# A change to a kernel

A Trainium2 kernel in raw Bass. Each change is traced through the code before it is run; then its result is given, and at the end why.

## The inputs

From the reference program:

~~~python
D_MODEL = 2048
BATCH = 1
SEQ = 256
DEPTH = 2
DEC_BATCH = 8
DEC_SEQ = 8
PAST_LEN = 2048
PAGE_SIZE = 128
N_EVEN = (DEPTH + 1) // 2
N_ODD = DEPTH // 2
NORM_EPS = 1e-5
NEG_INF = -1e30
SSD_INNER = D_MODEL
SSD_HEADDIM = 64
SSD_HEADS = SSD_INNER // SSD_HEADDIM
SSD_GROUPS = 4
SSD_STATE = 128
SSD_CONV = 4
SSD_CHUNK = 128
CONV_CH = SSD_INNER + 2 * SSD_GROUPS * SSD_STATE
SC_DIM = D_MODEL
SC_WIDTH = 3
EV_SPLITS = [SSD_INNER, CONV_CH, SSD_HEADS, SC_DIM, SC_DIM, SC_DIM, SC_DIM]
EV_IN = sum(EV_SPLITS)
EV_MIX = SSD_INNER + SC_DIM
ATT_HEADS = 16
KV_HEADS = 4
HEAD_DIM = 128
Q_PER_KV = ATT_HEADS // KV_HEADS
ATT_Q = ATT_HEADS * HEAD_DIM
ATT_KV = KV_HEADS * HEAD_DIM
ATT_IN = 2 * ATT_Q + 2 * ATT_KV
MOBA_BLOCK = 256
MOBA_TOPK = 3
MOBA_QCHUNK = 16
PAGES_PER_BLOCK = MOBA_BLOCK // PAGE_SIZE
N_MEM = 256
CA_HEADS = 4
CA_HEAD_DIM = 128
CA_W = CA_HEADS * CA_HEAD_DIM
kernel_name = 'hybrid_ssd_shortconv_moba_memxattn_step'
~~~

The reference program's inputs, by name, type and shape:

~~~text
x_prompt: float32 [1, 256, 2048]
x_sample: float32 [8, 8, 2048]
mem_prompt: float32 [1, 256, 2048]
cache_k: float32 [1, 160, 128, 4, 128]
cache_v: float32 [1, 160, 128, 4, 128]
page_table: int32 [8, 16]
state_conv: float32 [1, 8, 3, 3072]
state_ssm: float32 [1, 8, 32, 64, 128]
state_sc: float32 [1, 8, 2, 2048]
cache_mem_k: float32 [2, 8, 256, 4, 128]
cache_mem_v: float32 [2, 8, 256, 4, 128]
norm_mix_w: float32 [2, 2048]
norm_cross_w: float32 [2, 2048]
norm_mem_w: float32 [2, 2048]
final_norm_w: float32 [2048]
ev_w_in: float32 [1, 2048, 13344]
ev_conv_w: float32 [1, 4, 3072]
ev_conv_b: float32 [1, 3072]
ev_dt_bias: float32 [1, 32]
ev_a_log: float32 [1, 32]
ev_d_skip: float32 [1, 32]
ev_norm_w: float32 [1, 2048]
ev_sc_w: float32 [1, 3, 2048]
ev_w_out: float32 [1, 4096, 2048]
od_w_in: float32 [1, 2048, 5120]
od_w_out: float32 [1, 2048, 2048]
ca_w_q: float32 [2, 2048, 1024]
ca_w_kv: float32 [2, 2048, 1024]
ca_w_out: float32 [2, 512, 2048]
~~~

## The kernel

This version passes the check below. Parts that the changes do not touch are left out, as marked.

~~~python
from contextlib import ExitStack, contextmanager
import numpy as np
import concourse.bass as bass
from concourse import mybir
F32 = mybir.dt.float32
F32R = mybir.dt.float32r
I32 = mybir.dt.int32
ACT = mybir.ActivationFunctionType
ALU = mybir.AluOpType
AX = mybir.AxisListType
ds = bass.ds
D = 2048
KC = D // 128
# ... lines 14 to 34 left out
VA_MIX, VA_CROSS, VA_FIN, VA_EV, VA_MEM, VA_N = 0, 32, 64, 80, 96, 128
# ... lines 36 to 44 left out
    same = (np.arange(64)[:, None] // TS) == (np.arange(64)[None, :] // TS)
# ... lines 46 to 71 left out
class Trunk:
    def __init__(self, nc, d):
        self.nc, self.d = nc, d
        self.src, self.through = [], []
        self.tile_bank, self.prior = [], []
        self.held = []
    def sems(self, label, names):
        made = {n: self.nc.alloc_semaphore(name=f"{label}_{n}") for n in names}
        self.held.append(made)
        return made
    def retire(self, keep):
        gone = [m for m in self.held if all(m is not k for k in keep)]
        self.held = list(keep)
        self.nc.clear_and_free_semaphores([x for m in gone for x in m.values()])
    def at(self, name, kb, shape, dtype=F32):
# ... lines 87 to 101 left out
class Proj:
    def __init__(self, e, srcs, cols=128, ntok=T, banks=(0, 1, 2, 3)):
        self.e, self.ntok, self.slots = e, ntok, len(srcs)
        self.tps = cols // 128
        self.kch = KC // self.tps
        self.slot0, self.tile0 = len(e.src), len(e.tile_bank)
        self.tiles = self.slots * self.tps
        for i, s in enumerate(srcs):
            e.src.append((s, cols))
            e.through.append(self.tile0 + (i + 1) * self.tps)
        for t in range(self.tiles):
            b = banks[t % len(banks)]
            e.prior.append(max([i for i, x in enumerate(e.tile_bank) if x == b], default=None))
            e.tile_bank.append(b)
    def bank(self, t):
        return self.e.bank[self.e.tile_bank[self.tile0 + t]]
    def parts(self, pe, t, rhs, ready=None):
# ... lines 119 to 125 left out
        if e.prior[g] is not None:
# ... lines 127 to 147 left out
    def begin(self, pe, tiles, ks, rhs):
        e, n = self.e, self.slot0 + tiles[0] // self.tps
        pe.wait_ge(e.w_hi, n + 1)
        for t in tiles:
            if e.prior[self.tile0 + t] is not None:
# ... lines 153 to 162 left out
    def end(self, pe, tiles, ks, rhs):
        e = self.e
        for t in tiles:
            (hi, lo), out = self.halves(t), self.bank(t)[:, 0:self.ntok]
            for k in ks:
                for w, x in ((hi, rhs(k)[0]), (hi, rhs(k)[1]), (lo, rhs(k)[0])):
                    m = e.nc.tensor.matmul(out, w[:, k, :], x, start=False, stop=k == ks[-1] and w is lo, skip_group_check=True)
# ... lines 170 to 172 left out
class MemProj:
    def __init__(self, e, w):
        self.e = e
        self.slot0 = self.tile0 = len(e.tile_bank)
        wv = w.rearrange("(c p) n -> p c n", p=128)
        for i in range(8):
            half, g = divmod(i, 4)
            e.src.append((wv[:, 4 * g:4 * g + 4, 512 * half:512 * half + 512], 512))
            e.through.append(self.tile0 + i + 1)
            e.prior.append(None)
            e.tile_bank.append(2 * half + g % 2)
# ... lines 184 to 207 left out
class Chain:
    def __init__(self, sem):
        self.sem, self.n = sem, 0
# ... lines 211 to 214 left out
    def hold(self, eng, n=None):
        eng.wait_ge(self.sem, self.n if n is None else n)
class Fills:
    def __init__(self, e, s, banks):
        self.e, self.s, self.banks = e, s, banks
        self.items, self.nth, self.count = [], [], {"v": 0, "s": 0}
# ... lines 221 to 245 left out
class Opening:
# ... lines 247 to 250 left out
    def __init__(self, e, kv):
# ... lines 252 to 302 left out
    def pool(self, pool):
        e, s, d, f = self.e, self.s, self.e.d, self.f
        vec = [("norm_mix_w", 0, VA_MIX), ("norm_cross_w", 0, VA_CROSS),
               ("final_norm_w", 0, VA_FIN), ("ev_norm_w", 0, VA_EV),
               ("ev_conv_w", 1, VB_CW), ("ev_conv_b", 1, VB_CB), ("ev_sc_w", 2, 0)]
        for name, t, row in vec:
            a = d[name]
            if len(a.shape) > 1:
                a = a.rearrange("a b -> (a b)" if len(a.shape) == 2 else "a b c -> (a b c)")
            n = a.shape[0] // 128
            pool.dma_start(self.rows[row:row + n, t, :], a.rearrange("(r p) -> r p", p=128)).then_inc(s["rows_in"], 16)
        e.nc.gpsimd.memset(self.xr[TSA:128, 2, :], 0.0).then_inc(s["x_pad"], 1)
        w = d["ev_w_in"][0].rearrange("(c p) n -> p c n", p=128)[:, :, OFF_DT:OFF_DT + SSD_HEADS]
        pool.wait_ge(s["x_in"], 32)
        for i in range(2):
            pool.dma_start(self.wdt[i][:], w[:, KC // 2 * i:KC // 2 * i + KC // 2, :]).then_inc(s["dtw_in"], 16)
        def store(layer, half):
            pool.wait_ge(e.bank_free, self.kv[layer].tile0 + 4 * half + 4)
            pool.dma_start(d[("mem_k_o", "mem_v_o")[half]][layer, 0].rearrange("(t p) h n -> p t (h n)", p=128), self.kvrows[:, half]).then_inc(s["stored"], 16)
        store(0, 0)
        store(0, 1)
        pool.wait_ge(s["mem_lo"], 2 * KC)
        pool.dma_start(self.crows[0:24, :], d["state_conv"][0].rearrange("b j n -> (b j) n")).then_inc(s["conv_in"], 16)
        pool.wait_ge(s["x_lo"], KC)
        pool.dma_start(e.spill, e.xt[:].rearrange("p c t -> p (c t)")).then_inc(s["spilled"], 16)
        store(1, 0)
        pool.wait_ge(e.pe_tile, self.kv[1].tile0 + 8)
        pool.dma_start(self.srows[0:16, :], d["state_sc"][0].rearrange("b j n -> (b j) n")).then_inc(s["sc_in"], 16)
        store(1, 1)
# ... lines 332 to 346 left out
    def tensor(self, pe):
# ... lines 348 to 353 left out
        for i in range(16):
            layer, j = divmod(i, 8)
            if layer == 0 and j < 4:
                pe.wait_ge(s["mem_lo"], 4 * j + 4)
            if layer == 1 and j < 4:
                pe.wait_ge(s["mem_lo"], KC + 4 * j + 4)
            if layer and j % 4 == 0:
                pe.wait_ge(e.bank_free, self.kv[0].tile0 + j + 4)
            self.kv[layer].slot(pe, j, self.mem_split)
# ... lines 363 to 400 left out
    def mem_high(self, act, layer, c):
        e = self.e
        src = self.memt[:, c, :] if layer else e.bank[self.f.banks[self.mem[c // 2] % 3]][:, 256 * (c % 2):256 * (c % 2) + 256]
        e.nc.scalar.activation(self.mem_split[0][:, c, :], src, ACT.Copy,
                               scale=e.va[:, VA_MEM + KC * layer + c:VA_MEM + KC * layer + c + 1]).then_inc(self.s["mem_hi"], 1)
# ... lines 406 to 467 left out
    def mem_low(self, dve, layer, c):
        e, s, i = self.e, self.s, c // 2
        if layer == 0 and i == 0:
            dve.wait_ge(s["mem_hi_v"], c + 1)
        else:
            dve.wait_ge(s["mem_hi"], KC * layer + c - 1)
        if layer == 0 and c % 2 == 0:
            self.f.out_of(dve, self.mem[i])
        e.nc.vector.scalar_tensor_tensor(self.mem_split[1][:, c, :], self.memt[:, c, :], e.va[:, VA_MEM + KC * layer + c:VA_MEM + KC * layer + c + 1],
# ... lines 477 to 482 left out
    def rows_out(self, dve, layer, half):
        e, s = self.e, self.s
        self.kv[layer].done(dve, 4 * half + 3)
        if layer:
# ... lines 487 to 557 left out
class Conv:
    PAD = CW - 1 + TP + NB * (CW - 1 + TS)
    SEMS = ["zeroed", "hist", "step", "conv_done", "silu_done", "tails"]
    def __init__(self, e, p, opening):
        self.e, self.p, self.o = e, p, opening
        self.s = e.sems("conv", self.SEMS)
        self.pad = [e.at(f"conv_pad{i}", 182 + 1.375 * i, [128, self.PAD]) for i in range(2)]
        self.y = [e.at(f"conv_y{i}", 184.75 + 1.375 * i, [128, self.PAD]) for i in range(2)]
        self.chain = Chain(self.s["step"])
# ... lines 567 to 616 left out
class ShortConv:
    PAD = SCW - 1 + TP + NB * (SCW - 1 + TS)
    SEMS = ["zeroed", "hist", "step", "conv_done", "tails", "gate", "made"]
    def __init__(self, e, p, opening):
        self.e, self.p, self.o = e, p, opening
        self.s = e.sems("sc", self.SEMS)
        self.t1 = e.at("sc_c", 182, [128, T])
        self.pad = e.at("sc_pad", 183.25, [128, self.PAD])
        self.y = e.at("sc_y", 184.625, [128, self.PAD])
        self.u = e.at("sc_u", 186, [128, T])
        self.t2 = e.at("sc_gate", 187.25, [128, T])
        self.chain = Chain(self.s["step"])
# ... lines 629 to 706 left out
class Scan:
# ... lines 708 to 714 left out
    def __init__(self, e, opening, conv):
        nc = e.nc
        self.e, self.o, self.conv = e, opening, conv
        self.s = e.sems("scan", self.SEMS)
        ring = e.sems("scan", [f"s0_{k}{i}" for k in ("in", "stored") for i in range(4)])
        self.s0_in, self.s0_stored = [[ring[f"s0_{k}{i}"] for i in range(4)] for k in ("in", "stored")]
        self.chain = Chain(self.s["step"])
        H3 = [128, 3, SSD_HEADS]
        self.a, self.acs, self.dtd = e.at("scan_a", 200.375, H3)[:], e.at("scan_acs", 200.75, H3), e.at("scan_dtd", 201.125, H3)
        self.etot = e.at("scan_etot", 201.5, H3)
        self.etot_hp = e.at("scan_etot_hp", 201.875, [128, KC, NB])
        self.sp3 = e.at("scan_sums3", 202.375, [96, T], F32R)
        self.dhp = e.at("scan_dhp", 203.625, [128, KC])
        self.head = e.at("head_rows", 203.6875, [128, 2, SSD_HEADS])
        self.x, self.u, self.q, self.w = [e.at(f"softplus_{n}", 188 + 0.375 * i, H3) for i, n in enumerate("xuqw")]
        self.dec = e.at("scan_dec", 189.5, H3)
        self.th, self.th2 = e.at("sums_hi", 191, [96, T], F32R), e.at("sums_lo_r", 192.25, [96, T], F32R)
        self.tl = e.at("sums_lo", 193.5, [96, T])
        self.tot8 = e.at("batch_totals", 194.75, [SSD_HEADS, NB])
        self.sel = e.at("sel3", 194.875, [96, SSD_HEADS])
        self.spm, self.onesr = e.at("sums_by_head", 195.5, [96, 8, 128], F32R), e.at("ones_r", 199.5, [96, 128], F32R)
        self.drow = e.at("d_skip_row", 195.125, [128, SSD_HEADS])
        self.mx, self.ce = e.at("scan_mx", 4, [128, 8, 128]), e.at("scan_ce", 8, [128, 8, 128])
        self.s0 = [e.at(f"s0_{i}", 12 + 2 * i, [128, 4, 128]) for i in range(4)]
        self.s0t = [e.at(f"s0t_{i}", 20 + 2 * i, [128, 512]) for i in range(2)]
        self.xr, self.xd = e.at("scan_xr", 174, [128, 512]), e.at("scan_xd", 176, [128, 512])
        self.st, self.pst = e.at("scan_state", 178, [128, 512]), e.at("state_rows", 180, [128, 4, 128])
        self.bmk = e.at("b_masked", 188.5, [TSA, 4, 128])
        self.btok, self.cbm = e.at("scan_btok", 192.5, [128, 128]), e.at("scan_cbm", 193, [128, 128])
# ... lines 744 to 772 left out
    def pool(self, pool):
        s, d = self.s, self.e.d
        pool.wait_ge(self.o.s["spilled"], 16)
        def load(q):
            pool.dma_start(self.s0[q % 4][:], group_rows(d["state_ssm"], self.ORDER[q % NB])[q // NB]).then_inc(self.s0_in[q % 4], 16)
        for q in range(4):
            load(q)
        for g in range(GROUPS):
            pool.wait_ge(s["pst_out"], g + 1)
            pool.dma_start(group_rows(d["ssm_prompt_o"], 0)[g], self.pst[:]).then_inc(s["pst_stored"], 16)
            for i in range(NB):
                q = NB * g + i
                pool.wait_ge(s["new_out"], q + 1)
                pool.dma_start(group_rows(d["ssm_sample_o"], self.ORDER[i])[g], self.s0[q % 4][:]).then_inc(self.s0_stored[q % 4], 16)
                if q + 4 < NB * GROUPS:
                    pool.wait_ge(self.s0_stored[q % 4], 16 * (q // 4 + 1))
                    load(q + 4)
# ... lines 790 to 1110 left out
class Gate:
    SEMS = ["silu", "gated", "first", "squared", "added", "sums", "var", "std", "rstd", "normed", "y_hi", "y_lo", "ysc_hi", "ysc_lo",
            "xt_in", "step"]
    def __init__(self, e, p, scan, sc):
        self.e, self.p, self.scan, self.sc = e, p, scan, sc
        self.s = e.sems("gate", self.SEMS)
        self.rg = e.at("group_r", 144, [128, GROUPS, T])
        self.z = [e.at(f"gate_z{i}", 149 + 1.25 * i, [128, T]) for i in range(2)]
        self.sq = e.at("gate_sq", 151.5, [128, T])
        self.acc = e.at("gate_sums", 152.75, [128, T])
        self.ysc_split = [e.at("ysc_hi", 184, [128, KC, T], F32R), e.at("ysc_lo", 154, [128, KC, T], F32R)]
        self.y_split = [e.at("y_hi", 84, [128, KC, T], F32R), e.at("y_lo", 124, [128, KC, T], F32R)]
    def pool(self, pool):
        e = self.e
        pool.wait_ge(self.scan.s["joined"], 3 * GROUPS)
        pool.wait_ge(self.scan.s["incoming"], NB * GROUPS)
        pool.dma_start(e.xt[:].rearrange("p c t -> p (c t)"), e.spill).then_inc(self.s["xt_in"], 16)
    def scalar(self, act, t):
# ... lines 1129 to 1134 left out
        if t:
# ... lines 1136 to 1143 left out
            else:
                if c % 4 > 1:
                    act.wait_ge(s["added"], c - c // 4 - 1)
                a(self.sq[:], e.xbc(c), ACT.Square).then_inc(s["squared"], 1)
# ... lines 1148 to 1158 left out
    def vector_square(self, dve, c):
# ... lines 1160 to 1164 left out
        dve.wait_ge(s["squared"], n)
        if c % 4 > 1:
            dve.wait_ge(s["added"], n - 1)
        v.tensor_tensor(self.acc[:], self.acc[:], self.sq[:], ALU.add).then_inc(s["added"], 1)
    def vector_ysc(self, dve, c):
        e, s = self.e, self.s
        dve.wait_ge(s["ysc_hi"], c + 1)
        e.nc.vector.tensor_tensor(self.ysc_split[1][:, c, :], e.ysc[:, c, :], self.ysc_split[0][:, c, :].bitcast(F32),
                                  ALU.subtract).then_inc(s["ysc_lo"], 1)
    def sums(self, pe, g):
        e, s = self.e, self.s
        pe.wait_ge(s["added"], 3 * g + 3)
        pe.wait_ge(s["first"], g + 1)
        if g >= 2:
            pe.wait_ge(s["var"], g - 1)
        else:
            pe.wait_ge(self.scan.s["new_out"], NB * GROUPS)
        e.nc.tensor.matmul(e.bank[6 + g % 2][:, 0:T], e.ones, self.acc[:], start=True, stop=True).then_inc(s["sums"], 1)
    def variance(self, dve, g):
        e, s = self.e, self.s
        dve.wait_ge(s["sums"], g + 1)
        e.nc.vector.tensor_scalar(self.rg[:, g, :], e.bank[6 + g % 2][:, 0:T], 1.0 / 512, EPS, ALU.mult, ALU.add).then_inc(s["var"], 1)
    def root(self, act, g):
        s = self.s
        act.wait_ge(s["var"], g + 1)
        self.e.nc.scalar.activation(self.rg[:, g, :], self.rg[:, g, :], ACT.Sqrt).then_inc(s["std"], 1)
    def inverse(self, dve, g):
        s = self.s
        dve.wait_ge(s["std"], g + 1)
        self.e.nc.vector.reciprocal(self.rg[:, g, :], self.rg[:, g, :]).then_inc(s["rstd"], 1)
    def norm(self, dve, c):
        e, s = self.e, self.s
        dve.wait_ge(s["rstd"], c // 4 + 1)
        e.nc.vector.scalar_tensor_tensor(e.xbc(c), e.xbc(c), e.va[:, VA_EV + c:VA_EV + c + 1], self.rg[:, c // 4, :],
                                         ALU.mult, ALU.mult).then_inc(s["normed"], 1)
    def y_high(self, act, c):
        e, s = self.e, self.s
        act.wait_ge(s["normed"], c + 1)
        e.nc.scalar.activation(self.y_split[0][:, c, :], e.xbc(c), ACT.Copy).then_inc(s["y_hi"], 1)
    def y_low(self, dve, c):
        e, s = self.e, self.s
        dve.wait_ge(s["y_hi"], c + 1)
        e.nc.vector.tensor_tensor(self.y_split[1][:, c, :], e.xbc(c), self.y_split[0][:, c, :].bitcast(F32), ALU.subtract).then_inc(s["y_lo"], 1)
    def ysc_rhs(self, k):
        return self.ysc_split[0][:, k, :], self.ysc_split[1][:, k, :]
    def y_rhs(self, k):
        return self.y_split[0][:, k, :], self.y_split[1][:, k, :]
class TailRows:
    SEMS = ["turned", "out_v", "out_s", "stored"]
    def __init__(self, e, scan, conv, sc):
        self.e, self.scan, self.conv, self.sc = e, scan, conv, sc
        self.s = e.sems("tails", self.SEMS)
        self.rows = [e.at(f"tail_rows{i}", 174 + 2 * i, [27, 512]) for i in range(4)]
        self.f = Fills(e, self.s, (3, 4, 5))
        self.count = CCH // 4 + KC // 4
        for i in range(self.count):
            src, c, n = (e.tail, 4 * i, 27) if i < 6 else (e.sctail, 4 * (i - 6), 18)
            self.f.add("s", [(128 * a, src[:, c + a, :], 128, n) for a in range(4)], n, 512, self.rows[i % 4][0:n, :])
    def tensor(self, pe, i):
        if i == 0:
            pe.wait_ge(self.scan.s["pst_out"], GROUPS)
            pe.wait_ge(self.scan.s["s0t"], NB * GROUPS)
            pe.wait_ge(self.conv.s["tails"], CCH)
            pe.wait_ge(self.sc.s["tails"], KC)
        if i < self.count:
            self.f.tensor(pe, i)
    def scalar(self, act, i):
        if i == 0:
            act.wait_ge(self.scan.s["pst_stored"], 16 * GROUPS)
        if i < self.count:
            if i >= 4:
                act.wait_ge(self.s["stored"], 32 * (i - 3))
            self.f.copy(act, i)
    def pool(self, pool):
        d, s = self.e.d, self.s
        for i in range(self.count):
            self.f.out_of(pool, i)
            k = "conv" if i < 6 else "sc"
            cs = slice(512 * i, 512 * i + 512) if i < 6 else slice(512 * (i - 6), 512 * (i - 6) + 512)
            n, per = (3, 24) if i < 6 else (2, 16)
            pool.dma_start(d[f"{k}_prompt_o"][0, 0][:, cs], self.rows[i % 4][0:n, :]).then_inc(s["stored"], 16)
            pool.dma_start(d[f"{k}_sample_o"][0].rearrange("b j n -> (b j) n")[:, cs], self.rows[i % 4][n:n + per, :]).then_inc(s["stored"], 16)
# ... lines 1247 to 1253 stand in the diff
        self.s = e.sems(label, self.SEMS)
        self.sq = [e.at(f"{label}_sq{i}", sq_kb + 1.25 * i, [128, T]) for i in range(2)]
        if wcol is not None:
            self.split = [e.at(f"{label}_x_hi", 104, [128, KC, T], F32R), e.at(f"{label}_x_lo", 184, [128, KC, T], F32R)]
    def vector(self, dve, t):
        e, p = self.e, self.p
        p.done(dve, t)
        e.nc.vector.tensor_tensor(e.xt[:, t, :], e.xt[:, t, :], p.bank(t)[:, 0:T], ALU.add).then_inc(e.bank_free, 1)
    def scalar(self, act, t):
        e, s, a = self.e, self.s, self.e.nc.scalar.activation
        act.wait_ge(e.bank_free, self.p.tile0 + t + 1)
        if self.wcol is not None:
            a(self.split[0][:, t, :], e.xt[:, t, :], ACT.Copy, scale=e.va[:, self.wcol + t:self.wcol + t + 1]).then_inc(s["x_hi"], 1)
        if t >= 3:
            act.wait_ge(s["added"], t - 2)
        a(e.squares if t == 0 else self.sq[t % 2][:], e.xt[:, t, :], ACT.Square).then_inc(s["squared"], 1)
    def vector_split(self, dve, t):
        e, s, v = self.e, self.s, self.e.nc.vector
        if self.wcol is not None:
# ... lines 1273 to 1283 stand in the diff
        pe.wait_ge(self.s["x_lo"], k + 1)
    def norm_tensor(self, pe):
        e, s = self.e, self.s
        pe.wait_ge(s["added"], KC - 1)
        e.nc.tensor.matmul(e.bank[self.bank][:, 0:T], e.ones, e.squares, start=True, stop=True).then_inc(s["sums"], 1)
    def norm_var(self, dve):
        e, s = self.e, self.s
        dve.wait_ge(s["sums"], 1)
        e.nc.vector.tensor_scalar(e.r[:], e.bank[self.bank][:, 0:T], 1.0 / D, EPS, ALU.mult, ALU.add).then_inc(s["var"], 1)
    def norm_scalar(self, act):
        e, s = self.e, self.s
        act.wait_ge(s["var"], 1)
        e.nc.scalar.activation(e.r[:], e.r[:], ACT.Sqrt).then_inc(s["std"], 1)
    def norm_vector(self, dve):
        e, s = self.e, self.s
        dve.wait_ge(s["std"], 1)
        e.nc.vector.reciprocal(e.r[:], e.r[:]).then_inc(s["rstd"], 1)
        dve.wait_ge(s["rstd"], 1)
def program(e, kv, p_xbc, p_sc, p_z, p_evs, p_evy, later_layers):
    nc = e.nc
    o = Opening(e, kv)
    conv = Conv(e, p_xbc, o)
    sc = ShortConv(e, p_sc, o)
    scan = Scan(e, o, conv)
    gate = Gate(e, p_z, scan, sc)
    tails = TailRows(e, scan, conv, sc)
    res_s = Residual(e, "evs", p_evs, 149, normed=False)
    res = Residual(e, "evy", p_evy, 149, VA_CROSS)
    end = p_evy.slot0 + p_evy.slots
    join = e.sems("join", ["cleared", "y_stored"])
    e.y_stored = join["y_stored"]
    late = []
    with nc.Block() as block:
        @block.gpsimd
        def _(pool):
            o.pool(pool)
            scan.pool_early(pool)
            scan.pool(pool)
            gate.pool(pool)
            scan.pool_done(pool)
            tails.pool(pool)
            pool.wait_ge(o.s["stored"], 64)
            pool.wait_ge(e.pe_tile, p_evy.tile0 + 4)
            pool.wait_ge(e.w_hi, p_evy.slot0 + AHEAD + 4)
            pool.wait_ge(e.w_lo, p_evy.slot0 + AHEAD + 4)
            e.retire((res.s, join))
# ... lines 1330 to 1335 stand in the diff
        @block.sync
        def _(sp):
            o.sync(sp)
            for n in range(RAW, end + RAW):
                e.load(sp, n)
            sp.wait_ge(join["cleared"], 1)
            x0.sync(sp)
            moba.sync(sp)
            x1.sync(sp)
            last.sync(sp)
        @block.tensor
        def _(pe):
            o.tensor(pe)
            for j in range(CCH):
                p_xbc.tile(pe, j, e.a_rhs)
                o.tensor_late(pe, j)
                scan.tensor_early(pe, j)
            for j in range(4 * KC):
                for kind, g, a in scan.steps(j):
                    scan.tensor(pe, kind, g, a)
                p_sc.tile(pe, j, e.a_rhs)
            for j in range(KC):
                if j in (6, 10, 14):
                    gate.sums(pe, j // 4 - 1)
                p_z.tile(pe, j, e.a_rhs)
            for j in range(KC):
                if j == 2:
                    gate.sums(pe, 3)
                p_evs.tile(pe, j, gate.ysc_rhs, (lambda pe, k: pe.wait_ge(gate.s["ysc_lo"], k + 1)) if j == 0 else None)
                tails.tensor(pe, j)
            for j in range(KC):
                p_evy.tile(pe, j, gate.y_rhs, (lambda pe, k: pe.wait_ge(gate.s["y_lo"], k + 1)) if j == 0 else None)
            pe.wait_ge(join["cleared"], 1)
            x0.tensor_program(pe)
            moba.tensor_program(pe)
            x1.tensor_program(pe)
            last.tensor(pe, x1)
        @block.scalar
        def _(act):
            o.scalar(act)
            m = p_xbc.slot0
            for j in range(CCH):
                e.high(act, m + j + AHEAD)
                o.scalar_late(act, j)
                conv.scalar(act, j)
                scan.scalar_early(act, j)
            m = p_sc.slot0
            for j in range(4 * KC):
                e.high(act, m + j + AHEAD)
                if j == 0:
                    conv.scalar(act, CCH)
                sc.scalar(act, j - 1, conv)
                for kind, g, a in scan.steps(j):
                    scan.scalar(act, kind, g, a)
            m = p_z.slot0
            for j in range(KC):
                e.high(act, m + j + AHEAD)
                if j == 0:
                    sc.scalar(act, 4 * KC - 1, conv)
                gate.scalar(act, j)
                if j in (7, 11, 15):
                    gate.root(act, j // 4 - 1)
            m = p_evs.slot0
            for j in range(KC):
                e.high(act, m + j + AHEAD)
                if j == 0:
                    gate.scalar(act, KC)
                if j == 3:
                    gate.root(act, 3)
                if j == 0:
                    p_z.done(act, KC - 1)
                gate.y_high(act, j)
                if j:
                    tails.scalar(act, j - 1)
            m = p_evy.slot0
            for j in range(KC + 1):
                if j < KC:
                    e.high(act, m + j + AHEAD)
                if j == 1:
                    p_evs.done(act, KC - 1)
                if j:
                    res.scalar(act, j - 1)
            act.wait_ge(join["cleared"], 1)
            x0.scalar_program(act)
# ... lines 1420 to 1423 left out
        def _(dve):
            o.vector(dve)
            m = p_xbc.slot0
            for j in range(CCH):
                o.vector_late(dve, j)
                if j:
                    conv.vector(dve, j - 1)
                e.low(dve, m + j + AHEAD)
                scan.vector_early(dve, j)
            m = p_sc.slot0
            for j in range(4 * KC):
                if j == 0:
                    conv.vector(dve, CCH - 1)
                else:
                    sc.vector(dve, j - 1)
                e.low(dve, m + j + AHEAD)
                for kind, g, a in scan.steps(j):
                    scan.vector(dve, kind, g, a)
            m = p_z.slot0
            for j in range(KC):
                if j == 0:
                    sc.vector(dve, 4 * KC - 1)
                    sc.finish(dve, KC - 1)
                else:
                    gate.vector(dve, j - 1)
                e.low(dve, m + j + AHEAD)
                if j:
                    gate.vector_gate(dve, j - 1)
                gate.vector_ysc(dve, j)
                if j > 1:
                    gate.vector_square(dve, j - 2)
                if j in (7, 11, 15):
                    gate.variance(dve, j // 4 - 1)
                if j in (8, 12):
                    gate.inverse(dve, j // 4 - 2)
            m = p_evs.slot0
            for j in range(KC):
                if j == 0:
                    gate.vector(dve, KC - 1)
                else:
                    if j == 1:
                        dve.wait_ge(gate.s["xt_in"], 16)
                    res_s.vector(dve, j - 1)
                e.low(dve, m + j + AHEAD)
                if j == 0:
                    gate.vector_gate(dve, KC - 1)
                    gate.vector_square(dve, KC - 2)
                    gate.inverse(dve, 2)
                if j == 1:
                    gate.vector_square(dve, KC - 1)
                if j == 2:
                    gate.variance(dve, 3)
                if j == 4:
                    gate.inverse(dve, 3)
                gate.norm(dve, j)
                if j:
                    gate.y_low(dve, j - 1)
            m = p_evy.slot0
            for j in range(KC + 1):
                if j == 0:
                    res_s.vector(dve, KC - 1)
                    gate.y_low(dve, KC - 1)
                else:
                    res.vector(dve, j - 1)
                if j < KC:
                    e.low(dve, m + j + AHEAD)
                if j:
                    res.vector_split(dve, j - 1)
            dve.wait_ge(join["cleared"], 1)
            x0.vector_program(dve)
            moba.vector_program(dve)
            x1.vector_program(dve)
            last.vector(dve)
def weave(pe, parts, steps, run):
    for _ in range(12):
        next(parts, None)
    for step in steps:
        run(pe, step)
class Cross:
    SEMS = ["kr_in0", "kr_in1", "kr_in2", "vm_in", "v_in0", "v_in1", "v_in2", "turned", "turn_out", "zeroed", "q_out",
            "p_scores", "p_max", "p_exped", "p_recip", "p_probs", "scores", "negmax", "exped", "recips", "used", "o_rows", "o_turned",
            "tanh", "swish", "gated", "s_gated", "hi", "lo"]
# ... lines 1506 to 1512 stand in the diff
        self.qt, self.gt = e.at(f"{L}_q", 84, [128, CAH, T]), e.at(f"{L}_g", 89, [128, CAH, T])
        self.vm, self.km = e.at(f"{L}_vm", 94, [128, 2, 512]), e.at(f"{L}_km", 98, [128, CAH, NM])
        self.kt = [e.at(f"{L}_kt{b}", 124 + 4 * b, [128, CAH, NM]) for b in range(NB)]
        self.kr = [e.at(f"{L}_krows{i}", 156 + 4 * i, [128, 2, 512]) for i in range(3)]
        self.vr = [e.at(f"{L}_vrows{b}", kb, [128, 2, 512]) for b, kb in enumerate((168, 172, 176, 156, 160, 164, 124, 128))]
        self.qm = e.at(f"{L}_qm", 180, [128, NB, CAH, 32])
        self.p_, self.pt = e.at(f"{L}_p", 102, [128, 2, TP]), e.at(f"{L}_pt", 204, [128, 512])
        self.sp_, self.spt = e.at(f"{L}_sp", 132, [128, 2, NM]), e.at(f"{L}_spt", 134, [128, 512])
        self.orows = e.at(f"{L}_orows", 136, [128, 2, 512])
        self.split = [e.at(f"{L}_o_{p}", 140 + 5 * i, [128, CAH, T], F32R) for i, p in enumerate(("hi", "lo"))]
        self.th = [e.at(f"{L}_tanh{i}", kb, [128, T]) for i, kb in enumerate((26.5, 206.5))]
        self.nm1, self.den1, self.rec1, self.nm, self.den, self.rec = [
            e.at(f"{L}_{n}", 206 + 0.0625 * i, [128, 2]) for i, n in enumerate(("negmax1", "den1", "rec1", "negmax", "den", "rec"))]
        self.fill = {}
        for qr in range(32):
            for step in self.steps(qr):
                if step[0] in ("K", "pT", "pO", "XT", "OT"):
                    self.fill[step] = len(self.fill)
    def steps(self, qr):
        for t in range(2):
            if qr == 4 + t:
                yield "K", 0, t
            for b in range(NB):
                if qr == 6 + 2 * b + t:
                    yield "K", b + 1, t
        for h in range(CAH):
            if qr == 13 + 4 * h:
                yield "pO", h, 0
            if qr == 11 + 4 * h:
                yield "pT", h, 0
            if qr == 8 + 4 * h:
                yield "pS", h, 0
        for b, at in enumerate((18, 18, 19, 19, 20, 20, 21, 22)):
            if qr == at:
                yield "S", b, 0
        if qr == 24:
            yield "XT", 0, 0
        for b in range(NB):
            if qr == 26 + b // 4:
                yield "V", b, 0
        if qr == 29:
            yield "OT", 0, 0
            yield "OT", 1, 0
    def out_of(self, eng, key):
        eng.wait_ge(self.s["turn_out"], self.fill[key] + 1)
    def turned(self, eng, key):
        eng.wait_ge(self.s["turned"], self.fill[key] + 1)
    def turn_bank(self, pe, key):
        i = self.fill[key]
        if i >= 3:
            pe.wait_ge(self.s["turn_out"], i - 2)
        return self.e.bank[self.TN[i % 3]]
    def sync(self, sp):
        e, s, d, layer, m = self.e, self.s, self.e.d, self.layer, self.p.slot0
        rows = lambda a: a.rearrange("(t p) h n -> p t (h n)", p=128)
        def keys(c):
            if c >= 3:
                self.turned(sp, ("K", c - 3, 1))
            src = d["cache_mem_k"][layer, c - 1] if c else d["mem_k_o"][layer, 0]
            sp.dma_start(self.kr[c % 3][:], rows(src)).then_inc(self.kr_in[c % 3], 16)
        def values(b):
            if 3 <= b < 6:
                self.turned(sp, ("K", b + 3, 1))
            if b >= 6:
                sp.wait_ge(s["scores"], b - 5)
            sp.dma_start(self.vr[b][:], rows(d["cache_mem_v"][layer, b])).then_inc(s[f"v_in{min(b // 3, 2)}"], 16)
        sp.wait_ge(e.pe_tile, self.p.tile0)
        for c in range(3):
            keys(c)
        sp.dma_start(self.vm[:], rows(d["mem_v_o"][layer, 0])).then_inc(s["vm_in"], 16)
        for qr in range(32):
            if qr and qr % 4 == 0 and m + qr // 4 - 1 + RAW < len(e.src):
                e.load(sp, m + qr // 4 - 1 + RAW)
            for c in range(3, NB + 1):
                if qr == 2 * (c - 3) + 6:
                    keys(c)
            for b, at in ((0, 9), (1, 11), (2, 13), (3, 18), (6, 19), (7, 19), (4, 20), (5, 22)):
                if qr == at:
                    values(b)
        for n in range(m + 7 + RAW, min(m + 8 + self.po.slots + RAW, len(e.src))):
# ... lines 1593 to 1719 left out
    def zero(self, dve):
        dve.wait_ge(self.rin.s["added"], KC - 1)
# ... lines 1722 to 1781 left out
    def tensor_program(self, pe):
# ... lines 1783 to 1796 left out
        for t in range(po.tiles):
            if t >= po.tps:
                po.tile(pe, t, self.rhs)
            if self.final:
                self.final.after_tile(pe, t, self)
    def scalar_program(self, act):
        e, po, rin, res, m, last = self.e, self.po, self.rin, self.res, self.p.slot0, len(self.e.src)
# ... lines 1804 to 1827 left out
        for t in range(po.tiles + 1):
# ... lines 1829 to 1831 left out
            if t and self.final:
                if t == 6:
                    self.final.table(act)
                self.final.scalar_tile(act, t - 1)
            elif t:
                res.scalar(act, t - 1)
    def vector_program(self, dve):
        e, po, rin, res, m, last = self.e, self.po, self.rin, self.res, self.p.slot0, len(self.e.src)
# ... lines 1840 to 1877 left out
        for t in range(po.tiles + 2):
            if 1 <= t <= po.tiles:
                res.vector(dve, t - 1)
                if self.final and t == 5:
                    self.final.vector_start(dve)
                if self.final:
                    self.final.vector_tile(dve, t - 1)
# ... lines 1885 to 1887 left out
            if t > 1 and not self.final:
                res.vector_split(dve, t - 2)
class Moba:
# ... lines 1891 to 1896 left out
    def __init__(self, e, p_in, p_out, res_in):
        self.e, self.p, self.po, self.rin = e, p_in, p_out, res_in
        self.res = Residual(e, "odo", p_out, 179, VA_CROSS + KC)
# ... lines 1900 to 2021 left out
    def pool(self, pool):
        e, s, d = self.e, self.s, self.e.d
        pool.wait_ge(self.rin.s["x_lo"], KC)
        pool.dma_start(e.spill, e.xt[:].rearrange("p c t -> p (c t)")).then_inc(s["spilled"], 16)
        pool.dma_start(self.keys[:], d["c_keys"]).then_inc(s["tables_in"], 16)
        pool.dma_start(self.unit[:], d["c_unit"]).then_inc(s["tables_in"], 16)
        pool.wait_ge(s["spilled"], 16)
        e.nc.gpsimd.memset(self.pt_own[TSA:128, :], 0.0).then_inc(s["zeroed"], 1)
        e.nc.gpsimd.memset(self.vrows[TSA:128, 2, :], 0.0).then_inc(s["zeroed"], 1)
        pool.dma_start(self.own[:], d["c_own"].rearrange("p (b t) -> p b t", b=8)).then_inc(s["tables_in"], 16)
        pool.dma_start(self.dist[:], d["c_dist"].rearrange("p (r k) -> p r k", r=2)).then_inc(s["tables_in"], 16)
        def store_keys(n):
            self.out_of(pool, ("rows", self.order.index(16 + n), 0))
            pool.dma_start(d["k_prompt_o"][0, 0].rearrange("(t p) h c -> p t h c", p=128)[:, :, n, :], self.krows[n % 2][:, 0:2, :]).then_inc(s["rows_stored"], 16)
            pool.dma_start(d["k_sample_o"][0].rearrange("b t h c -> (b t) h c")[:, n, :], self.krows[n % 2][0:TSA, 2, :]).then_inc(s["rows_stored"], 16)
        store_keys(0)
        store_keys(1)
        pool.wait_ge(s["table_in"], 16)
        for Q in range(32):
            if Q == 2:
                store_keys(2)
                store_keys(3)
            if Q == 31:
                self.out_of(pool, ("rows", self.order.index(23), 0))
                pool.dma_start(d["v_prompt_o"][0, 0].rearrange("(t p) h c -> p t (h c)", p=128), self.vrows[:, 0:2, :]).then_inc(s["rows_stored"], 16)
                pool.dma_start(d["v_sample_o"][0].rearrange("b t h c -> (b t) (h c)"), self.vrows[0:TSA, 2, :]).then_inc(s["rows_stored"], 16)
            for bi in range(2 if Q < self.SHARED else 1):
                self.page(pool, "v", Q, bi, (s["v_used"], Q - 1) if Q >= 2 else None)
        self.out_of(pool, ("OT", 7, 0))
        pool.wait_ge(s["p_probs"], AH)
        pool.dma_start(e.xt[:].rearrange("p c t -> p (c t)"), e.spill).then_inc(s["xt_in"], 16)
        pool.wait_ge(s["rows_stored"], 16 * 10)
# ... lines 2054 to 2399 left out
    def scalar_program(self, act):
        e, rin, res, m, n = self.e, self.rin, self.res, self.p.slot0, len(self.order)
# ... lines 2402 to 2427 left out
        for j in range(KC + 1):
# ... lines 2429 to 2434 left out
            if j:
                res.scalar(act, j - 1)
    def vector_program(self, dve):
        e, rin, res, m, n = self.e, self.rin, self.res, self.p.slot0, len(self.order)
# ... lines 2439 to 2477 left out
        for j in range(KC + 1):
# ... lines 2479 to 2485 left out
            else:
                res.vector(dve, j - 1)
            if j < KC and m + n + j + AHEAD < len(e.src):
                e.low(dve, m + n + j + AHEAD)
            if j:
                res.vector_split(dve, j - 1)
class Final:
    SEMS = ["w_in", "cleared", "turned", "squared", "out", "tail_sq", "tail_add", "sums", "parts", "pre", "table", "var", "std", "recip",
# ... lines 2494 to 2499 left out
    def __init__(self, e, p_q, p_out):
        self.e, self.pq, self.po = e, p_q, p_out
        self.s = e.sems("final", self.SEMS)
        self.rows = e.at("y_rows", 100, [128, 3, D])
        self.w = e.at("y_w", 184, [128, D])
        self.junk = e.at("y_squares", 192, [128, 512])
        self.sq = [e.at(f"y_tile_squares{i}", 194 + 1.25 * i, [128, T]) for i in range(2)]
        self.part = e.at("y_parts", 197, [128, 3, 3])
        self.pre, self.r, self.one = [e.at(f"y_{n}", 197.25 + 0.0625 * i, [128, w]) for i, (n, w) in enumerate((("pre", 3), ("rstd", 3), ("one", 1)))]
    def size(self, u):
        return 128 if u < 2 else TSA
    def pool(self, pool):
        e, s, d = self.e, self.s, self.e.d
        pool.wait_ge(e.pe_tile, self.pq.tile0 + self.pq.tiles)
        pool.dma_start(self.w[:], d["final_norm_w"].unsqueeze(0).to_broadcast([128, D])).then_inc(s["w_in"], 16)
    def turn(self, pe, c, cross):
# ... lines 2516 to 2520 left out
        elif q == 0:
            pe.wait_ge(s["out"], 3 * g)
            pe.wait_ge(s["squared"], 3 * g)
# ... lines 2524 to 2535 left out
    def scalar_tile(self, act, t):
        e, s, a = self.e, self.s, self.e.nc.scalar.activation
        if t >= 12:
# ... lines 2539 to 2541 left out
            a(e.squares if t == 12 else self.sq[t % 2][:], e.xt[:, t, :], ACT.Square).then_inc(s["tail_sq"], 1)
        if t in self.OUT_AFTER:
            g = self.OUT_AFTER[t]
            act.wait_ge(s["turned"], 4 * g + 4)
            for i, u in enumerate((0, 2, 1)):
                if u == 1:
                    act.wait_ge(s["out"], 3 * g + 1)
                if 3 * g + i:
                    act.wait_ge(s["squared"], 3 * g + i)
                n = self.size(u)
                a(self.junk[0:n, :], e.bank[self.BANKS[u]][0:n, :], ACT.Square, accum_out=self.part[0:n, u, g:g + 1]).then_inc(s["squared"], 1)
# ... lines 2553 to 2557 left out
    def vector_tile(self, dve, t):
        e, s, v = self.e, self.s, self.e.nc.vector
        if t >= 14:
# ... lines 2561 to 2563 left out
            v.tensor_tensor(e.squares, e.squares, self.sq[(t - 1) % 2][:], ALU.add).then_inc(s["tail_add"], 1)
        if t in self.OUT_AFTER:
# ... lines 2566 to 2569 left out
            for i, u in enumerate((1, 0, 2)):
                if i:
                    dve.wait_ge(s["squared"], 3 * g + i)
                n, cs = self.size(u), slice(512 * g, 512 * g + 512)
                v.tensor_tensor(self.rows[0:n, u, cs], e.bank[self.BANKS[u]][0:n, :], self.w[0:n, cs], ALU.mult).then_inc(s["out"], 1)
    def tensor(self, pe, cross):
        e, s = self.e, self.s
        self.turn(pe, 14, cross)
        for i, (x, name, n) in enumerate(((e.squares, "tail_add", 2), (self.sq[1][:], "tail_sq", 4))):
# ... lines 2579 to 2584 left out
    def vector(self, dve):
        e, s, v = self.e, self.s, self.e.nc.vector
        dve.wait_ge(s["squared"], 9)
# ... lines 2588 to 2627 left out
def build(nc, d):
    e = Trunk(nc, d)
    with ExitStack() as ctx:
# ... lines 2631 to 2635 left out
        token_sums = e.at("squares", 24, [128, T])
        e.squares = token_sums[:]
# ... lines 2638 to 2650 left out
        sem = lambda n: ctx.enter_context(nc.semaphore(n))
# ... lines 2652 to 2668 left out
        def later_layers(res):
            x0 = Cross(e, 0, p_xq[0], p_xo[0], res, VA_MIX + KC)
            moba = Moba(e, p_od, p_odo, x0.res)
            last = Final(e, p_xq[1], p_xo[1])
            x1 = Cross(e, 1, p_xq[1], p_xo[1], moba.res, None, last)
            return x0, moba, x1, last
# ... lines 2675 to 2697 left out
~~~

## The check

Each version is built for the chip and then run in the instruction-level simulator with its race detector on. The run must end, and the outputs must be finite and agree with the reference within bounds. A version can fail by a data race, a semaphore race, a deadlock, NaN or inf, wrong values, a read of memory that it has not written, or a refusal by the build. The simulator fills memory that was never written with NaN and refuses most reads of bytes that still belong to an earlier tile.

## Change 1, to the kernel above

~~~diff
--- before.py
+++ after.py
@@ -1247,7 +1247,8 @@
             pool.wait_ge(s["stored"], 32 * (i + 1))
 class Residual:
     SEMS = ["squared", "added", "x_hi", "x_lo", "sums", "var", "std", "rstd"]
-    def __init__(self, e, label, p, sq_kb, wcol=None, sums_bank=7, normed=True):
+    def __init__(self, e, label, p, sq_kb, wcol=None, sums_bank=7, normed=True, pooled=False):
+        self.pooled = pooled
         self.e, self.p, self.wcol, self.bank = e, p, wcol, sums_bank
         if not normed:
             return
@@ -1273,11 +1274,19 @@
             dve.wait_ge(s["x_hi"], t + 1)
             v.scalar_tensor_tensor(self.split[1][:, t, :], e.xt[:, t, :], e.va[:, self.wcol + t:self.wcol + t + 1],
                                    self.split[0][:, t, :].bitcast(F32), ALU.mult, ALU.subtract).then_inc(s["x_lo"], 1)
-        if t:
+        if t and not self.pooled:
             dve.wait_ge(s["squared"], t + 1)
             if t > 1:
                 dve.wait_ge(s["added"], t - 1)
             v.tensor_tensor(e.squares, e.squares, self.sq[t % 2][:], ALU.add).then_inc(s["added"], 1)
+    def pool(self, pool):
+        e, s = self.e, self.s
+        for t in range(1, KC):
+            pool.wait_ge(s["squared"], t + 1)
+            if t > 1:
+                pool.wait_ge(s["added"], t - 1)
+            e.nc.gpsimd.tensor_tensor(e.squares, e.squares, self.sq[t % 2][:], ALU.add).then_inc(s["added"], 1)
+        pool.wait_ge(s["added"], KC - 1)
     def rhs(self, k):
         return self.split[0][:, k, :], self.split[1][:, k, :]
     def ready(self, pe, k):
@@ -1330,6 +1339,7 @@
             pool.sem_inc(join["cleared"], 1)
             late.extend(later_layers(res))
             x0, moba, x1, last = late
+            x0.res.pool(pool)
             moba.pool(pool)
             last.pool(pool)
         x0, moba, x1, last = late
@@ -1506,7 +1516,7 @@
     TN, PS, SS, OUT = (3, 4, 5), 2, 6, (7, 2)
     def __init__(self, e, layer, p_q, p_out, res_in, wcol, final=None):
         self.e, self.layer, self.p, self.po, self.rin, self.final = e, layer, p_q, p_out, res_in, final
-        self.res = Residual(e, f"xo{layer}", p_out, 152.5, wcol, normed=final is None)
+        self.res = Residual(e, f"xo{layer}", p_out, 152.5, wcol, normed=final is None, pooled=layer == 0)
         L = f"x{layer}"
         self.s = e.sems(L, self.SEMS)
         self.kr_in = [self.s[f"kr_in{i}"] for i in range(3)]
~~~

### Trace

1. The diff, hunk by hunk.
- Hunk 1: `Residual.__init__` gains `pooled=False` and stores `self.pooled`. No buffer or semaphore is added.
- Hunk 2: in `vector_split` the add into `e.squares` is skipped when `pooled`. Its waits on `squared` and `added` go with it. A new `Residual.pool` issues the same add on GpSimd for t = 1..15. It touches `e.squares` (24 KiB, [128, T]), `self.sq[0..1]`, `s["squared"]` and `s["added"]`.
- Hunk 3: `x0.res.pool(pool)` is placed on the GpSimd queue after `sem_inc(join["cleared"])` and before `moba.pool(pool)`.
- Hunk 4: `Cross` passes `pooled=layer == 0`, so only residual "xo0" changes. Its `sq` tiles lie at 152.5 and 153.75 KiB.

2. Construction. `self.pooled` is set before the `if not normed: return`. For x0, `final` is None, so `normed` is True, and `self.s` and `self.sq` exist. x1 gets `pooled=False`, and `last` replaces its `vector_split`. "evy" and "odo" keep the default. Every name resolves.

3. Operand legality. `e.nc.gpsimd.tensor_tensor(e.squares, e.squares, self.sq[t % 2][:], ALU.add)` has three operands made by `e.at`, fp32 by default, each [128, T]. None is a PSUM bank. The Trainium skill, "GPSIMD Engine Reference", gives an fp32 `tensor_tensor` add as an instruction of that engine and forbids only PSUM operands. It warns that consecutive Pool instructions are no barrier between cores. Here each add after the first waits on `added` for the one before. The instruction is legal.

4. Who writes the inputs first? `res.scalar(act, t)` writes `e.squares` with the Square at t = 0 and `sq[t % 2]` for t >= 1. Each write increments `squared`. `Cross.scalar_program` runs `for t in range(po.tiles + 1)` and calls `res.scalar(act, t - 1)`, so `squared` reaches po.tiles. The passing `norm_tensor` waits `added >= KC - 1 = 15`, and the old adds ran for t = 1..po.tiles-1. That makes po.tiles 16, which matches `range(1, KC)`.

5. Read-after-write, by hand.
- t = 1: waits `squared >= 2`. Both `e.squares` (t = 0) and `sq[1]` are written. `added` becomes 1.
- t = 2: waits `squared >= 3` and `added >= 1`, reads `sq[0]`. `added` becomes 2.
- t = 8: waits `squared >= 9` and `added >= 7`, reads `sq[0]`.
- t = 15: waits `squared >= 16` and `added >= 14`, reads `sq[1]`. `added` becomes 15, and the closing wait for 15 is met.
Only ScalarE increments `squared` and only GpSimd now increments `added`. Each wait value therefore names one instruction.

6. Write-after-read on `sq`. ScalarE at tile t overwrites the slot last read by add t-2. The line is `if t >= 3: act.wait_ge(s["added"], t - 2)`. Add u leaves `added` = u, so t = 3 waits for add 1, which read `sq[1]`. t = 15 waits for add 13. At t = 1 and t = 2 the slots have no earlier reader in this residual. The guard does not depend on which engine does the add.

7. What did the removed VectorE waits also order? The old `dve.wait_ge(s["squared"], t + 1)` told VectorE that ScalarE's Square had finished reading `e.xt[:, t, :]` and writing `sq`. The question is whether a later VectorE write to `xt`, to `e.squares` or to 152.5–155 KiB relied on it.
- Within x0, `res.vector(dve, t)` writes only `xt[:, t, :]` before ScalarE reads it, guarded by `bank_free`.
- `dve.wait_ge(s["x_hi"], t + 1)` remains. It covers the Copy, which precedes the Square, so it does not cover the Square.
- `norm_var` waits `sums >= 1`. That follows `pe.wait_ge(s["added"], KC - 1)`, which follows `squared >= 16` through GpSimd. After it VectorE is ordered behind every Square and every add.
- Where Moba calls `norm_var`, and what Moba's VectorE writes before it, is left out. So are Moba's buffer addresses.
The printed lines show no VectorE write in that window.

8. Does an access tied to `x_lo` lose an order? Before the change, `x_lo` = t+1 came behind VectorE's wait on `squared >= t` for the previous tile, so `x_lo >= 16` implied `squared >= 15`. Now it implies `x_hi >= 16`. On ScalarE Copy 15 is issued after Square 14.
The printed consumer is `moba.pool`, with `pool.wait_ge(self.rin.s["x_lo"], KC)` followed by the spill, which reads `xt`. After `spilled` come memsets and loads that may reuse memory. All of these now sit behind `pool.wait_ge(s["added"], KC - 1)` on the same queue, which implies `squared >= 16`. This queue is ordered more strictly than before. TensorE's `ready` on `x_lo` reads only `split`.

9. Can the GpSimd queue deadlock? It now blocks on xo0's `squared` before `moba.pool`. In the passing code the first line of `moba.pool` already waits for xo0's `x_lo >= 16`, so nothing in x0 before that point needs any Moba pool work.
The remaining condition is Square 15. It needs `bank_free` from `res.vector` and `added >= 13`. Copy t+1 is issued after Square t, which waits on add t-2, which needs only `squared >= t-1` and `added >= t-3`. VectorE's `x_hi` wait at split t thus depends on adds up to t-3, which depend on nothing later. The chain is acyclic. `x0` has no pool method in the queue, and `last.pool` comes afterwards.

10. Semaphore life. xo0's semaphores are allocated in `later_layers(res)` after `e.retire((res.s, join))` and `sem_inc(join["cleared"])`. ScalarE increments `squared` only after its `wait_ge(join["cleared"], 1)`. GpSimd's waits come after the clear in its own queue. No clear follows in the printed program, and the count of semaphores is unchanged.

11. Previous user of `e.squares`. "evy" summed into it on VectorE and its `norm_tensor` read it. The first xo0 write is still ScalarE's at t = 0, which is unchanged, and every GpSimd access follows it through `squared >= 2`. The printed `Cross.zero` waits `rin.s["added"]`, which for x0 and x1 belongs to "evy" and "odo", both untouched.

12. Values. The sum runs over the same tiles in the same order, in fp32 on both engines. Port sharing with VectorE affects only time.

13. Weighing. No printed line gives a certain fault. The riskiest new access is the GpSimd read of `sq[t % 2]` with the in-place update of `e.squares`. It is closed by `pool.wait_ge(s["squared"], t + 1)`, `pool.wait_ge(s["added"], t - 1)` and ScalarE's `act.wait_ge(s["added"], t - 2)`. The one open possibility is a Moba write by VectorE or ScalarE over `sq` or `xt` before the norm chain, which would be a data race in lines left out. The forecast is a pass.

Verdict before the run: it passes the check (chance of passing: 77 in 100).

### Result

The version passed the check. It also gave the right result on a Trainium2 chip.

## Why change 1 passed

A near version failed with a data race:

~~~text
RaceCondition: Serialization hazard (Pool instruction with Q7 core 4 writing SBUF partitions 64-79 then Pool instruction with Q7 core 0 writing SBUF partitions 64-79): the earlier instruction is Pool instruction #130 and engine Pool is only synchronized with Pool instructions through #129 when the current instruction issues; two Q7 cores both reading, or both writing, the same 16 SBUF partitions at the same time can corrupt data and hang the Pool engine (seen on trn2 hardware). Make the Pool engine wait for the earlier instruction's completion before it issues the current one.
Earlier instruction:
[cut]
~~~

From that version to this one:

~~~diff
--- before.py
+++ after.py
@@ -1287,4 +1287,5 @@
                 pool.wait_ge(s["added"], t - 1)
             e.nc.gpsimd.tensor_tensor(e.squares, e.squares, self.sq[t % 2][:], ALU.add).then_inc(s["added"], 1)
+        pool.wait_ge(s["added"], KC - 1)
     def rhs(self, k):
         return self.split[0][:, k, :], self.split[1][:, k, :]
~~~

The weakest place is the seam on the GpSimd queue between the last add of `Residual.pool` and what `moba.pool` issues next. Inside the loop each add from t = 2 waits `added >= t - 1`, so adds 1 to 14 are each awaited by their successor. Add 15 has no successor, and only the closing `pool.wait_ge(s["added"], KC - 1)` (value 15) makes GpSimd await its completion.

The near version lacks that line. The message states the rule: two Pool instructions whose different Q7 cores write the same 16 partitions must be separated by a completion wait, whatever bytes they touch. It reports #130 (core 4, partitions 64-79) with Pool synchronized only through #129, which fits add 15 after `added >= 14`. The message, as cut here, does not show the pair. The later instruction is likely `memset(self.pt_own[TSA:128, :], 0.0)`, which would have core 0 on partitions 64-79 if TSA is 64 (8 × 8 tokens; not printed). Its waits on `x_lo` and `spilled` say nothing about add 15. Before the change no add of `Residual` stood on that queue.

The Trainium skill, "GPSIMD Engine Reference", warns only of a stale read across cores. The message goes further. The near version on a chip: not run.

The trace in hindsight. Step 8 decided it: it placed the memsets and loads of `moba.pool` behind `pool.wait_ge(s["added"], KC - 1)`. It credited that wait only with implying `squared >= 16`, not with separating add 15 from the next Pool instruction. Step 3 applied the Q7 warning only between adds, and step 13 omitted the closing wait from its list of closing lines. Steps 7, 9 and 10 rested partly on left-out lines of `Cross` and `Moba`. The detector's pass settles the doubt of steps 7 and 13 about an unordered Moba write over `sq` or `xt`, for the simulator.

To carry over. When a chain of adds moves onto GpSimd in raw Bass, check that a wait or an explicit drain makes GpSimd await the last one before the next GpSimd compute instruction in which a different Q7 core writes, or reads, the same 16 partitions, even one that writes a different buffer.
